# A change to a kernel

A Trainium2 kernel in raw Bass. Each change is traced through the code before it is run; then its result is given, and at the end why.

## The inputs

From the reference program:

~~~python
D_MODEL = 2048
BATCH = 1
SEQ = 256
DEPTH = 1
CONV_DIM = D_MODEL
CONV_WIDTH = 3
GDN_K_HEADS = 16
GDN_V_HEADS = 32
GDN_K_DIM = D_MODEL // GDN_K_HEADS
GDN_V_DIM = D_MODEL // GDN_V_HEADS
GDN_QK_WIDTH = GDN_K_HEADS * GDN_K_DIM
GDN_V_WIDTH = GDN_V_HEADS * GDN_V_DIM
GDN_CONV_WIDTH = 4
GDN_CHUNK = 64
FOX_HEADS = 16
FOX_DIM = D_MODEL // FOX_HEADS
FOX_WIDTH = FOX_HEADS * FOX_DIM
Q_BLOCK = 128
D_FF = 4 * D_MODEL
LN_EPS = 1e-5
NORM_EPS = 1e-6
DEEPNORM_ALPHA = (2 * DEPTH) ** 0.25
DEEPNORM_BETA = (8 * DEPTH) ** -0.25
SPLIT_SIZES = (CONV_DIM, CONV_DIM, CONV_DIM,
               GDN_QK_WIDTH, GDN_QK_WIDTH, GDN_V_WIDTH, GDN_V_WIDTH,
               GDN_V_HEADS, GDN_V_HEADS,
               FOX_WIDTH, FOX_WIDTH, FOX_WIDTH, FOX_HEADS,
               D_MODEL, D_MODEL, D_MODEL)
IN_WIDTH = sum(SPLIT_SIZES)
kernel_name = 'hybrid_conv_gdn_fox_gated_merge_deepnorm_adaln'
~~~

The reference program's inputs, by name, type and shape:

~~~text
x: float32 [1, 256, 2048]
c: float32 [1, 2048]
w_ada: float32 [1, 2048, 12288]
b_ada: float32 [1, 12288]
w_in: float32 [1, 2048, 26704]
conv_w: float32 [1, 3, 2048]
gdn_conv_w: float32 [1, 4, 6144]
gdn_a_log: float32 [1, 32]
gdn_dt_bias: float32 [1, 32]
gdn_norm_w: float32 [1, 64]
fox_f_bias: float32 [1, 16]
w_branch_a: float32 [1, 2048, 2048]
w_branch_b: float32 [1, 2048, 2048]
w_branch_c: float32 [1, 2048, 2048]
w_o: float32 [1, 2048, 2048]
ln1_g: float32 [1, 2048]
ln1_b: float32 [1, 2048]
w_ff1: float32 [1, 2048, 8192]
w_ff2: float32 [1, 8192, 2048]
ln2_g: float32 [1, 2048]
ln2_b: float32 [1, 2048]
~~~

## The kernel

This version passes the check below. Parts that the changes do not touch are left out, as marked.

~~~python
import concourse.bass as bass
from concourse import mybir
from contextlib import ExitStack
import math
F32 = mybir.dt.float32
F32R = mybir.dt.float32r
ALU = mybir.AluOpType
ACT = mybir.ActivationFunctionType
P = 128
S = 256
MT = S // P
D = 2048
KT = D // P
NC = 512
NCH = D // NC
BPC = NC // P
UK = 2
UPJ = KT // UK
RAWS = 4
PARTS = 4
LEAD = 3
U2 = 4
DFF = 4 * D
# ... lines 24 to 32 left out
TAPS_A, TAPS_G = 3, 4
LN_EPS, NORM_EPS = 1e-5, 1e-6
LOG_TERMS = 8
ALPHA = 2.0 ** 0.25
BIG = 1e30
NMOD = 6 * NCH
NMOD_FIRST = 2 * NCH
# ... lines 40 to 51 left out
MODS = 2
MMODS = NMOD - NMOD_FIRST - MODS * NCH
MAIN_RAW = MAIN_UNITS + MODS * UPJ
MOD_AFTER = (5, 7, 9, 11, 13, 15, 18, 21, 45, 47, 49, 51, 53, 55, 57, 60)
MERGES = 3 * NCH
MERGE_UNITS = MERGES * 2 * UPJ
# ... lines 58 to 60 left out
R_MERGE = R_MAIN + NCH * MAIN_RAW
R_OUT = R_MERGE + MERGE_UNITS + MMODS * UPJ
R_FF = R_OUT + NCH * UPJ
J_MERGE = NCH * len(MAIN_JOBS)
J_OUT = J_MERGE + 3 * NCH * 2
J_FF = J_OUT + NCH
FFQ = DFF // D
FF_JOBS = 2 * NCH
# ... lines 69 to 71 left out
AT_W, AT_D = (86, 91), (88, 93)
AT_Y, AT_Z, AT_X, AT_O = (95, 102), (96, 103), (98, 105), (99, 106)
AT_KS, AT_FK = 100, 108
# ... lines 75 to 80 stand in the diff
        g, half = divmod(n, 2)
        for m in range(UPJ):
            if half == 0 and g and m == UPJ // 2:
# ... lines 84 to 103 left out
def plain_place(u):
# ... lines 105 to 107 left out
        self.sem, self.per, self.made = sem, per, 0
    def value(self, i, k):
        return i * self.per + k
class Order:
    def __init__(self, eng, sem):
        self.eng, self.sem, self.base, self.i, self.pad, self.n, self.last = eng, sem, 0, 0, 0, 0, None
    def begin(self, i, pad):
        self.i, self.pad, self.n, self.last = i, pad, 0, None
    def do(self, ins, sig=None, k=None):
        if sig is None:
            self.n += 1
            ins.then_inc(self.sem, 1)
            self.last = (self.sem, self.i * self.pad + (self.base + self.n))
        else:
            sig.made += 1
            ins.then_inc(sig.sem, 1)
            self.last = (sig.sem, sig.value(self.i, k))
    def do_count(self, ins, sem, value):
        ins.then_inc(sem, 1)
        self.last = (sem, value)
    def after(self):
        if self.last is not None:
            self.eng.wait_ge(self.last[0], self.last[1])
            self.last = None
    def end(self, passes=1):
        assert self.n <= self.pad, (self.n, self.pad)
        self.after()
        if self.n:
            self.eng.wait_ge(self.sem, self.i * self.pad + (self.base + self.n))
        if self.pad > self.n:
            self.eng.sem_inc(self.sem, self.pad - self.n)
        self.base += passes * self.pad
        self.i = 0
def layer_program(nc, x, c, w_ada, b_ada, w_in, conv_w, gdn_conv_w, gdn_a_log, gdn_dt_bias,
# ... lines 142 to 144 left out
    with ctx:
# ... lines 146 to 157 left out
        w_hi = sb("w_hi", [P, PARTS, UK, NC], F32R)
        w_lo = sb("w_lo", [P, PARTS, UK, NC], F32R)
        u_hi = sb("u_hi", [P, KT, S], F32R)
        u_lo = sb("u_lo", [P, KT, S], F32R)
# ... lines 162 to 169 left out
        FQ = sb("FQ", [P, BPC, S])
        FK = sb("FK", [P, BPC, S])
# ... lines 172 to 174 left out
        TT = sb("TT", [P, KPC, QH, P])
# ... lines 176 to 184 left out
        VB = [VC[:, h, :].rearrange("p (t r c) -> p t r c", t=MT, r=2) for h in range(KPC)]
# ... lines 186 to 214 left out
        cur_cwa = sb("cur_cwa", [P, TAPS_A, BPC])
        eps_b = sb("eps_b", [P, 3])
# ... lines 217 to 239 left out
        z_hi = sb("z_hi", [P, KT, S], F32R, at=tmp_at)
        z_lo = sb("z_lo", [P, KT, S], F32R, at=tmp_at + 16384)
        merged = sb("merged", [P, MT, D], at=tmp_at + 32768)
        sig = sb("sig", [P, MT, NC], at=tmp_at + 49152)
        gated = sb("gated", [P, MT, NC], at=tmp_at + 53248)
        x1 = sb("x1", [P, MT, D], at=y_at)
        xr = sb("xr", [P, MT, D], at=y_at + 16384)
        gate_b = sb("gate_b", [P, D], at=y_at + 32768)
        u2_ring = sb("u2_ring", [P, U2, NC], at=y_at + 32768)
        ln_g = sb("ln_g", [P, D], at=y_at + 40960)
        ln_b = sb("ln_b", [P, D], at=tmp_at + 49152)
        gate2_b = sb("gate2_b", [P, D], at=tmp_at + 32768)
        ff_part = sb("ff_part", [P, MT, NC], at=tmp_at + 32768 + 8192)
        stats = sb("stats", [P, MT, NCH, 6], at=tmp_at + 57344)
        aggr = sb("aggr", [P, MT, 2], at=tmp_at + 57344 + 256)
        rstd = sb("rstd", [P, MT], at=tmp_at + 57344 + 288)
# ... lines 256 to 259 left out
        acc = [ctx.enter_context(nc.psum_tensor(f"acc{p}", [P, MT, NC], F32)) for p in range(2)]
        bank = [ctx.enter_context(nc.psum_tensor(f"bank{p}", [P, NC], F32)) for p in range(4)]
# ... lines 262 to 264 left out
        raw_free, hi_ready, lo_ready, units_used = (
            signal(n) for n in ("raw_free", "hi_ready", "lo_ready", "units_used"))
        acc_free = [signal(f"acc_free{p}") for p in range(2)]
        own = {n: ctx.enter_context(nc.semaphore(f"{n}_order")) for n in ("act", "dve", "pool")}
        met = {n: signal(f"{n}_met") for n in ("pe", "act", "dve", "pool")}
        c_in, x_in, p_in, g_in, ws_in, ln_in, stored, slots_granted, beta_out, beta_in, decay_out = (
            signal(n) for n in ("c_in", "x_in", "p_in", "g_in", "ws_in", "ln_in", "stored", "slots_granted",
# ... lines 272 to 275 left out
        N = {}
        for name, per in dict(
# ... lines 278 to 284 stand in the diff
                d_made=4, decay_made=4, kk_done=4, low_made=4, it_masked=4, tt_zero=1, yn_zero=1,
                inv_made=1, t_turned=2 * len(LEVELS), w_done=4 * len(LEVELS), w_made=4 * len(LEVELS),
                d_done=4 * len(LEVELS), tt_made=4 * len(LEVELS), vb_made=4,
                y_done=4 * MT, yn_made=4 * MT, z_done=4 * MT, r_made=4 * MT, x_done=4 * MT, vn_made=4 * MT,
                vs_made=4, s_made=4, ks_done=4, r1_made=4, qs_made=4, in_done=4 * MT, o0_made=4, o1_made=4,
# ... lines 290 to 296 stand in the diff
                macc_full=1, mcol_full=1, mod_full=1).items():
            N[name] = signal(name, per)
# ... lines 299 to 303 left out
        w_ff1_t = w_ff1[0].rearrange("(k p) n -> p k n", p=P)
# ... lines 305 to 323 left out
        def job_wait(eng, j):
            eng.wait_ge(units_used.sem, j * UPJ + (PARTS + UPJ))
        @block.sync
        def _(sp):
            def load(r, rl, src, k0, col):
                if not isinstance(col, int):
                    col = sp.snap(col)
                if not isinstance(k0, int):
                    k0 = sp.snap(k0)
                sp.wait_ge(raw_free.sem, r + 1)
                if isinstance(r, int) and RAWS <= r < len(FIRST) + RAWS:
                    kind, n, m = FIRST[r - RAWS]
                    if kind == "m":
                        sp.wait_ge(N["raw_summed"].sem, n * UPJ + m + 1)
                sp.sem_inc(slots_granted.sem, 1)
                sp.dma_start(raw[:, rl % RAWS, :, :], src[:, bass.ds(k0, UK), bass.ds(col, NC)]
                             ).then_inc(raw_ready[rl % RAWS].sem, 16)
# ... lines 341 to 379 left out
            with sp.Fori(0, NCH // 2) as i:
                for u in range(2 * UPJ):
                    load(i * (2 * UPJ) + (R_OUT + u), u, w_o_t, UK * (u % UPJ), i * (2 * NC) + u // UPJ * NC)
            with sp.Fori(0, FFQ) as q:
                for j in range(FF_JOBS):
                    for u in range(UPJ):
                        r = q * (FF_JOBS * UPJ) + (R_FF + j * UPJ + u)
                        if j < NCH:
# ... lines 388 to 395 stand in the diff
            sp.wait_ge(stored.sem, 16 * MT)
        @block.gpsimd
        def _(pool):
            o = Order(pool, own["pool"])
            g = nc.gpsimd
            o.begin(0, 60)
            o.do(g.memset(ident[:, :], 0.0))
# ... lines 403 to 463 left out
        def _(act):
            o = Order(act, own["act"])
            a = nc.scalar
            def activate(dst, src, func, name=None, k=None, **kw):
                o.do(a.activation(dst, src, func, **kw), N[name] if name else None, k)
            def hi_unit(n, u, r, rl):
                act.wait_ge(raw_ready[rl % RAWS].sem, r)
                act.wait_ge(units_used.sem, n + 1)
                a.activation(w_hi[:, u % PARTS, :, :], raw[:, rl % RAWS, :, :], ACT.Copy).then_inc(hi_ready.sem, 1)
            def slots(i, units, unit0, raws, raw0, place, count):
                def one():
                    s = count[0]
                    count[0] += 1
                    if s % 2 and s // 2 < units:
                        u = s // 2 + LEAD
                        rl = place(u)
                        hi_unit(i * units + (unit0 + u), u, i * (16 * raws // RAWS) + 16 * ((raw0 + rl) // RAWS + 1), rl)
                def go_on(times=1):
                    for _ in range(times):
                        one()
                return go_on
# ... lines 485 to 495 left out
            act.dma_start(rows[0:TAPS_A * KT, 3, :], conv_w[0].rearrange("w (r p) -> (w r) p", p=P)).then_inc(p_in.sem, 16)
            for at, n, src in ((0, VH, gdn_a_log), (VH, VH, gdn_dt_bias), (2 * VH, FH, fox_f_bias)):
                act.dma_start(gpar[:, at:at + n], src[0].partition_broadcast(P)).then_inc(g_in.sem, 16)
            act.dma_start(norm_w[:, :], gdn_norm_w[0].partition_broadcast(P)).then_inc(g_in.sem, 16)
# ... lines 500 to 524 left out
            for group in range(FIRST_GROUPS):
                act.wait_ge(N["mod_first"].sem, group + 1)
                for g in (2 * group, 2 * group + 1):
                    k = 2 * g
                    activate(uT[:, k, :], uT[:, k, :], ACT.Identity, "u_even", g + 1,
                             scale=mod[:, KT + k:KT + k + 1], bias=mod[:, k:k + 1])
# ... lines 531 to 541 left out
            for i in range(NCH):
# ... lines 543 to 550 left out
                def take_job(i, job, dst, func=ACT.Copy):
                    job_wait(act, i * len(MAIN_JOBS) + job)
                    o.do_count(a.activation(dst, acc[job % 2][:, :, :], func),
                               acc_free[job % 2].sem, i * (len(MAIN_JOBS) // 2) + (job // 2 + 2))
                def take_last(i):
                    act.wait_ge(N["c_turned"].sem, N["c_turned"].value(i, 2))
# ... lines 557 to 566 left out
                def load_decay():
                    for t in range(MT):
                        src = decay_d[t, i * VPC:(i + 1) * VPC, :].rearrange("(h r) c -> h (r c)", r=2)
                        act.dma_start(IT[:, :, 2 * t:2 * t + 2, :].rearrange("p h r c -> p h (r c)"),
                                      src.partition_broadcast(P)).then_inc(decay_in.sem, 16)
# ... lines 572 to 574 left out
                if i:
                    to(1)
                    take_last(i - 1)
                    act.wait_ge(N["c_turned"].sem, N["c_turned"].value(i - 1, 3))
# ... lines 579 to 594 left out
                if i == 0:
# ... lines 596 to 599 left out
                    act.wait_ge(N["beta_turned"].sem, 1)
                    activate(beta_T[0:VH, :, :], bank[0][0:VH, 0:MT * P].rearrange("p (m c) -> p m c", m=MT), ACT.Copy, scale=-1.0)
                    act.wait_ge(N["sums_done"].sem, 1)
# ... lines 603 to 611 left out
                    act.wait_ge(N["decay_left"].sem, 1)
# ... lines 613 to 729 left out
                for f in range(KPC):
                    for t in range(MT):
                        s_ = SC[:, f, t * P:(1 + 2 * t) * P]
                        activate(s_, s_, ACT.Copy, *(("prob_made", 1) if (f, t) == (KPC - 1, MT - 1) else ()),
                                 scale=fmax[:, 1, MT * f + t:MT * f + t + 1])
# ... lines 735 to 742 left out
                wait("c_turned", 1)
# ... lines 744 to 749 left out
                o.end(NCH if i == NCH - 1 else 0)
            o.begin(0, 4)
            take_last(NCH - 1)
            o.end()
            meet(act, "act", 1, o)
# ... lines 755 to 760 stand in the diff
                o.begin(0, 10)
                if b:
                    job_wait(act, J_MERGE + 2 * NCH * b - 1)
                hi_split(z_hi, yT[b], "y_hi", 4 * b + 1)
                o.end()
                o.begin(0, 10)
                for i in range(NCH):
                    g = b * NCH + i
                    while count[0] < g * 4 * UPJ + KT + 1:
                        next_slot()
                    j = J_MERGE + 2 * g
# ... lines 772 to 813 stand in the diff
                next_slot = slots(i, FF_JOBS * UPJ, J_FF * UPJ, FF_JOBS * UPJ, R_FF, plain_place, count)
                if i == 0:
                    for g in range(KT // 2):
# ... lines 817 to 819 left out
                            act.wait_ge(N["u2_lo"].sem, g - U2 + 1)
                        activate(u2(g, 0), bank[k % 4][:, 0:S], ACT.Identity, "u2_even", g + 1,
# ... lines 822 to 827 stand in the diff
                    o.end()
                    o.begin(0, 60)
                for j in range(NCH):
                    while count[0] < (j + 1) * KT:
                        next_slot()
                    job_wait(act, i * FF_JOBS + (J_FF + j))
                    if j:
                        act.wait_ge(N["h_turned"].sem, N["h_turned"].value(i, j))
                    o.do_count(a.activation(stage[:, :, :], acc[j % 2][:, :, :], ACT.Relu),
                               acc_free[j % 2].sem, i * (FF_JOBS // 2) + ((J_FF + j) // 2 + 2))
# ... lines 838 to 840 left out
                    act.wait_ge(N["h_turned"].sem, N["h_turned"].value(i, j + 1))
                    for h in range(2):
# ... lines 843 to 856 stand in the diff
            o = Order(dve, own["dve"])
            v = nc.vector
            def tt(dst, in0, in1, op, name=None, k=None):
                o.do(v.tensor_tensor(dst, in0, in1, op), N[name] if name else None, k)
            def ts(dst, in0, s1, s2, op0, op1=ALU.bypass, name=None, k=None):
                o.do(v.tensor_scalar(dst, in0, s1, s2, op0, op1), N[name] if name else None, k)
            def stt(dst, in0, scalar, in1, op0, op1, name=None, k=None):
                o.do(v.scalar_tensor_tensor(dst, in0, scalar, in1, op0, op1), N[name] if name else None, k)
            def copy(dst, src, name=None, k=None):
                o.do(v.tensor_copy(dst, src), N[name] if name else None, k)
            def lo_unit(n, u, rl):
                dve.wait_ge(hi_ready.sem, n + 1)
                dve.wait_ge(units_used.sem, n + 1)
                v.tensor_tensor(w_lo[:, u % PARTS, :, :], raw[:, rl % RAWS, :, :], w_hi[:, u % PARTS, :, :],
                                ALU.subtract).then_inc(lo_ready.sem, 1)
                dve.wait_ge(lo_ready.sem, n + 1)
# ... lines 873 to 885 left out
            def slots(i, units, unit0, raws, raw0, place, count):
                def one():
                    s = count[0]
                    count[0] += 1
                    if s % 2 and s // 2 < units:
                        u = s // 2 + LEAD
                        rl = place(u)
                        lo_unit(i * units + (unit0 + u), u, rl)
                        m = mod_after(u) if place is raw_place and u < MAIN_UNITS else None
                        if place is merge_place:
                            m = merge_mod_after(u)
                            if m is not None:
                                n = m // UPJ
                                if m % UPJ == 0 and n >= 2:
                                    dve.wait_ge(N["mcol_full"].sem, n - 1)
                                rl += 1
                                mod_unit(m % UPJ, 16 * ((raw0 + rl) // RAWS + 1), rl, macc[:, n % 2, :])
                                if m % UPJ == UPJ - 1:
                                    dve.sem_inc(N["macc_full"].sem, 1)
                        elif m is not None:
                            n = m // UPJ
                            if m % UPJ == 0 and (i or n >= 2):
                                dve.wait_ge(N["mcol_done"].sem, N["mcol_done"].value(i, n - 1))
                            rl += 1
                            mod_unit(m % UPJ, i * (16 * raws // RAWS) + 16 * ((raw0 + rl) // RAWS + 1), rl, macc[:, n % 2, :])
                            if m % UPJ == UPJ - 1:
                                dve.sem_inc(N["macc_ready"].sem, 1)
                def go_on(times=1):
                    for _ in range(times):
                        one()
                return go_on
# ... lines 917 to 964 left out
            for i in range(NCH):
# ... lines 966 to 997 left out
                def small_sums():
                    dve.wait_ge(N["sums_in"].sem, 1)
# ... lines 1000 to 1013 left out
                def taps(dst, srcs, w, ntap, sig_name, sig_k, between=0, first=0):
                    for n in range(first, ntap):
                        o.after()
                        for b in range(BPC):
                            tap = ntap - 1 - n
                            last = n == ntap - 1 and b == BPC - 1
                            args = (sig_name, sig_k) if last else (None, None)
                            if n == 0:
                                ts(dst[:, b, :], srcs(b), w(b, tap), None, ALU.mult, name=args[0], k=args[1])
                            else:
                                stt(dst[:, b, n:S], srcs(b)[:, 0:S - n], w(b, tap), dst[:, b, n:S], ALU.mult, ALU.add, *args)
                        next_slot(between)
# ... lines 1026 to 1031 left out
                def make_ya(i, count):
                    dve.wait_ge(N["c_turned"].sem, N["c_turned"].value(i, 3))
# ... lines 1034 to 1051 left out
                def take_heads():
                    dve.wait_ge(N["heads_made"].sem, 1)
# ... lines 1054 to 1130 left out
                for n, l in enumerate(LEVELS):
# ... lines 1132 to 1139 left out
                    for h in range(KPC):
                        wait("d_done", 4 * n + h + 1)
                        dst = second_halves(TT[:, h, :, :], l)
# ... lines 1143 to 1147 left out
                for t in range(MT):
                    to(AT_Z[t] + 1)
                    for h in range(KPC):
                        wait("z_done", 4 * t + h + 1)
                        for r in range(2):
                            dst = VB[h][low_rows, t, r, :]
                            stt(dst, bank[h][low_rows, r_cols(3 * P, r)], cur[low_rows, 2, t, 2 * h + r:2 * h + r + 1], dst,
                                ALU.mult, ALU.add, *(("r_made", 4 * t + h + 1) if r else ()))
                    if t == 0:
# ... lines 1157 to 1162 left out
                        for h in range(KPC):
                            wait("ks_done", h + 1)
                            for r in range(2):
                                dst = VB[h][:, 1, r, :]
# ... lines 1167 to 1211 left out
                for h in range(2):
                    for q in range(2):
                        copy(yT[2][:, bass.ds(i * BPC + 2 * h + q, 1), :].rearrange("p a b -> p (a b)"), bank[2 * h + q][:, 0:S],
                             *(("yc_made", 1) if (h, q) == (1, 1) else ()))
                to(AT_CH + 1)
                wait("cc_made", 1)
                wait("c_turned", 2)
                o.after()
# ... lines 1220 to 1226 stand in the diff
            make_ya(NCH - 1, NCH)
            o.end()
            meet(dve, "dve", 1, o)
            o.begin(0, 160)
            count = [0]
            next_slot = slots(0, MERGE_UNITS, J_MERGE * UPJ, 0, R_MERGE, merge_place, count)
            def merge_to(slot):
                while count[0] < slot:
                    next_slot()
                    n, at = divmod(count[0] - 6, MERGE_COLUMNS)
                    if at == 0 and 0 < n <= MMODS or count[0] == MERGE_UNITS * UK:
                        n = n - 1 if at == 0 else MMODS - 1
# ... lines 1239 to 1250 stand in the diff
                    dve.wait_ge(acc_free[0].sem, j // 2 + 2)
                    mg = merged[:, :, i * NC:(i + 1) * NC]
                    if b:
                        o.do_count(v.tensor_tensor(gated[:, :, :], sig[:, :, :], acc[1][:, :, :], ALU.mult), acc_free[1].sem, j // 2 + 2)
                        o.after()
                        o.do_count(v.tensor_tensor(mg, mg, gated[:, :, :], ALU.add), N["merged_made"].sem, g + 1)
                    else:
                        o.do_count(v.tensor_tensor(mg, sig[:, :, :], acc[1][:, :, :], ALU.mult), acc_free[1].sem, j // 2 + 2)
# ... lines 1259 to 1268 stand in the diff
            ts(scale2, scale2, 1.0, None, ALU.add)
            o.after()
            tt(lnc[:, :, :], lnc[:, :, :], scale2.unsqueeze(1).broadcast_to([P, 2, KT]), ALU.mult)
            o.after()
            tt(lnc[:, 1, :], lnc[:, 1, :], mod[:, 3 * KT:4 * KT], ALU.add)
            o.after()
            ts(ln_g[:, :], ln_g[:, :], ALPHA, None, ALU.mult)
# ... lines 1276 to 1309 stand in the diff
            for i in range(FFQ):
                if i:
                    o.begin(i, 20)
                count = [0]
                next_slot = slots(i, FF_JOBS * UPJ, J_FF * UPJ, FF_JOBS * UPJ, R_FF, plain_place, count)
                if i == 0:
                    for g in range(KT // 2):
                        k = 2 * g + 1
                        dve.wait_ge(N["xhat_turned"].sem, k + 1)
                        if g >= U2:
                            dve.wait_ge(N["u2_lo"].sem, g - U2 + 1)
# ... lines 1321 to 1326 stand in the diff
                    o.after()
                    for n in range(2 * NCH):
                        next_slot(2)
                        cols = slice(n // 2 * NC, (n // 2 + 1) * NC)
                        if n % 2 == 0:
                            tt(xr[:, :, cols], x1[:, :, cols], ln_g[:, cols].unsqueeze(1).broadcast_to([P, MT, NC]), ALU.mult)
# ... lines 1333 to 1338 left out
                for j in range(NCH):
                    while count[0] < (j + 1) * KT:
# ... lines 1341 to 1343 left out
                    dve.wait_ge(N["h_hi"].sem, N["h_hi"].value(i, j + 1))
                    for h in range(2):
# ... lines 1346 to 1351 stand in the diff
                    cols = slice((j - NCH) * NC, (j - NCH + 1) * NC)
                    gb = gate2_b[:, cols].unsqueeze(1).broadcast_to([P, MT, NC])
                    o.after()
                    o.do_count(v.tensor_tensor(ff_part[:, :, :], acc[j % 2][:, :, :], gb, ALU.mult), acc_free[j % 2].sem,
                               i * (FF_JOBS // 2) + ((J_FF + j) // 2 + 2))
                    o.after()
                    tt(xr[:, :, cols], xr[:, :, cols], ff_part[:, :, :], ALU.add)
# ... lines 1359 to 1369 stand in the diff
            o.after()
        @block.tensor
        def _(pe):
            t_ = nc.tensor
            def mm(dst, lhsT, rhs, start=True, stop=True):
                return t_.matmul(dst, lhsT, rhs, start=start, stop=stop)
            def turn(dst, src):
                return t_.transpose(dst, src, ident[:, :])
            def k_tile(n, u, q, dst, j, left):
                k = UK * (u % UPJ) + q
                hi, lo = left
                if q == 0:
                    pe.wait_ge(lo_ready.sem, n + 1)
                if k == 0:
                    pe.wait_ge(acc_free[dst].sem, j)
                sl = u % PARTS
                for m in range(MT):
                    ms = slice(m * P, (m + 1) * P)
                    mm(acc[dst][:, m, :], hi[:, k, ms], w_hi[:, sl, q, :], k == 0, False)
                    mm(acc[dst][:, m, :], hi[:, k, ms], w_lo[:, sl, q, :], False, False)
# ... lines 1390 to 1395 stand in the diff
                    count[0] += 1
                    if s < 2 * units:
                        job = s // KT
                        k_tile(i * units + (unit0 + s // 2), s // 2, s % 2, job % 2,
                               i * (units // UPJ // 2) + (unit0 // UPJ + job) // 2 + 1, left(job, s))
                def go_on(times=1):
                    for _ in range(times):
                        one()
                return go_on
            pe.sem_inc(units_used.sem, PARTS)
            pe.sem_inc(acc_free[0].sem, 1)
            pe.sem_inc(acc_free[1].sem, 1)
# ... lines 1408 to 1425 left out
            def first_unit(n, m):
# ... lines 1427 to 1431 left out
                mm(acc[1][0:1, n % 2, :], c_act[:, k:k + 1], raw[:, r % RAWS, 1, :], m == 0, m == UPJ - 1).then_inc(N["raw_summed"].sem, 1)
# ... lines 1433 to 1475 left out
            def small_sums():
                pe.wait_ge(N["logs_made"].sem, 1)
                pe.wait_ge(N["beta_made"].sem, 1)
                for m in range(MT):
                    last = turn(bank[0][0:VH, m * P:(m + 1) * P], heads[:, 2, m, :])
                last.then_inc(N["beta_turned"].sem, 1)
# ... lines 1482 to 1488 left out
                mm(bank[1][:, at + FH:at + 2 * FH], upper[:, :], sm2[:, 1, 2 * VH:NSM], False, True).then_inc(N["sums_done"].sem, 1)
            for i in range(NCH):
# ... lines 1491 to 1494 left out
                def wait_taken(i, job):
                    pe.wait_ge(acc_free[job % 2].sem, i * (len(MAIN_JOBS) // 2) + (job // 2 + 2))
# ... lines 1497 to 1519 left out
                if i:
                    pe.wait_ge(N["ya_made"].sem, i)
# ... lines 1522 to 1524 left out
                if i:
                    pe.wait_ge(N["ch_made"].sem, i)
# ... lines 1527 to 1628 left out
                for h in range(KPC):
                    wait("s_made", h + 1)
                    wait("o0_made", h + 1)
                    mm(bank[h][:, 3 * P:4 * P], KC[:, h, P:2 * P], ST[h]).then_inc(N["ks_done"].sem, 1)
# ... lines 1633 to 1688 left out
            def merge_left(job, s):
                if job % 2 == 0:
                    return u_hi, u_lo
# ... lines 1692 to 1699 stand in the diff
                    pe.wait_ge(N["mod_full"].sem, n - 3)
                for b in range(BPC):
# ... lines 1702 to 1717 stand in the diff
                        pe.wait_ge(N["gate_made"].sem, NCH)
                    for b in range(BPC):
# ... lines 1720 to 1732 stand in the diff
                pe.wait_ge(N["xhat_made"].sem, k // BPC + 1)
                if k >= 4:
                    pe.wait_ge(N["u2_odd" if k % 2 else "u2_even"].sem, k // 2 - 1)
                for m in range(MT):
                    last = turn(bank[k % 4][:, m * P:(m + 1) * P], x1[:, m, k * P:(k + 1) * P])
# ... lines 1738 to 1740 left out
            for i in range(FFQ):
                count = [0]
                def ff_left(job, s):
                    if i == 0 and job == 0 and s % 2 == 0:
                        pe.wait_ge(N["u2_lo"].sem, s // 2 + 1)
                    if job < NCH:
                        return u_hi, u_lo
                    if job == NCH and s % 2 == 0:
                        pe.wait_ge(N["h_lo"].sem, N["h_lo"].value(i, (s - NCH * KT) // 2 + 1))
                    return z_hi, z_lo
                next_slot = slots(i, FF_JOBS * UPJ, J_FF * UPJ, count, ff_left)
                if i == 0:
                    for k in range(6, KT):
# ... lines 1754 to 1759 stand in the diff
                        next_slot(2)
                        pe.wait_ge(N["squared"].sem, N["squared"].value(i, j + 1))
                        for b in range(BPC):
                            for m in range(MT):
                                last = turn(bank[2 * (j % 2) + b // 2][:, (b % 2) * S + m * P:(b % 2) * S + (m + 1) * P],
# ... lines 1765 to 1781 left out
~~~

## The check

Each version is built for the chip and then run in the instruction-level simulator with its race detector on. The run must end, and the outputs must be finite and agree with the reference within bounds. A version can fail by a data race, a semaphore race, a deadlock, NaN or inf, wrong values, a read of memory that it has not written, or a refusal by the build. The simulator fills memory that was never written with NaN and refuses most reads of bytes that still belong to an earlier tile. The race detector takes semaphore waits and drains, with what follows from them, as order. Queue order serves between TensorE's matmuls and transposes, except in the row-tile case below; on another engine it does not order a compute instruction's write after an earlier compute instruction's read, whatever the distance. It also counts as data races, when nothing orders them, two engines on one PSUM bank and 32-partition quadrant, reads included; two matmuls from different row tiles of one tiling mode into one bank and quadrant; and two Pool instructions in which different Q7 cores both read or both write the same 16 partitions, the cores being counted from each operand's start partition. A wait on an engine's compute instruction covers its earlier compute instructions. Most reads of SBUF or PSUM bytes last written under another tensor's name are refused, padding included.

## Change 1, to the kernel above

~~~diff
--- before.py
+++ after.py
@@ -75,6 +75,7 @@
 AT_SCORES, AT_YB, AT_PROB, AT_YC, AT_CC, AT_CH = 114, 122, 132, 136, 139, 146
 SLOTS = 2 * MAIN_UNITS
 BETA_UNIT = 24
+AT_HALF = NCH * KT - PARTS * UK
 AT_SMALL, AT_SUMS = KT + 1, 36
 def first_units():
     for n in range(NMOD_FIRST):
@@ -278,7 +279,7 @@
                 ident_made=1, masks_made=1, c_turned_in=1, c_made=1, x_turned=1, x_copied=1, rows_turned=1, rows_in=1,
                 macc_first=1, mcol_first=1, mod_first=1, raw_summed=1, row_in=1, u_even=1, u_odd=1,
                 u_hi_made=1, u_lo_made=1, small_done=1, small_in=1, small_neg=1, small_exp=1, small_sp=1, logs_made=1,
-                beta_made=1, beta_turned=1, sums_done=1, sums_in=1, decay_left=1, heads_made=1, ln_var=1, ln_rstd=1, out_made=1,
+                beta_made=1, beta_turned=1, sums_done=1, sums_in=1, decay_left=1, heads_made=1, ln_var=1, ln_root=1, half_done=1, out_made=1,
                 macc_ready=MODS, mcol_done=MODS, mod_made=MODS,
                 turned=3, taps_in=1, tap_made=3, conv_made=3, silu_made=3, sq_made=1, ssq_done=1, rn_made=1, qk_made=1,
                 tok_done=2, k_tok_in=1, v_tok_in=1,
@@ -290,7 +291,7 @@
                 osq_made=MT, rms_in=1, rms_out=1, rms_used=1, yb_tok=MT, yb_turned=1, yb_made=1,
                 f_turned=2, f_made=2, cum_done=1, bias_made=1, scores_done=1, fmax_made=1,
                 scored=1, fexp_made=1, finv_made=1, prob_made=1, prob_turned=1, probT_made=1, yc_done=1, yc_made=1,
-                c_turned=3, cc_made=1, ch_made=1, conv3_made=1, ya_made=1,
+                c_turned=3, cc_made=1, ch_made=1, ya_made=1,
                 y_hi=1, y_lo=1, z_turned=1, z_hi_made=1, z_lo_made=1, gate_done=1, gate_made=1,
                 merged_made=1, xhat_made=1, xhat_turned=1, u2_even=1, u2_odd=1, u2_hi=1, u2_lo=1,
                 base_made=1, squared=NCH, h_turned=NCH, h_hi=NCH, h_lo=UPJ,
@@ -388,8 +389,6 @@
                             load(r, u, w_ff1_t, UK * u, q * D + j * NC)
                         else:
                             load(r, u, w_ff2_t, q * KT + UK * u, (j - NCH) * NC)
-            for u in range(LEAD):
-                load(R_FF + FFQ * FF_JOBS * UPJ + u, u, w_ff1_t, UK * u, 0)
             for m in range(MT):
                 sp.wait_ge(N["out_made"].sem, m + 1)
                 sp.dma_start(out[0, m * P:(m + 1) * P, :], x1[:, m, :]).then_inc(stored.sem, 16)
@@ -755,6 +754,9 @@
             def hi_split(dst, src, name, first):
                 for n in range(4):
                     activate(dst[:, 4 * n:4 * n + 4, :], src[:, 4 * n:4 * n + 4, :], ACT.Copy, name, first + n)
+            def take_merged(n):
+                act.wait_ge(N["z_turned"].sem, n + 1)
+                activate(u_hi[:, 2 * n:2 * n + 2, :], bank[n % 4][:, :].rearrange("p (a b) -> p a b", a=2), ACT.Copy, "z_hi_made", n + 1)
             count = [0]
             next_slot = slots(0, MERGE_UNITS, J_MERGE * UPJ, 0, R_MERGE, merge_place, count)
             for b in range(3):
@@ -772,42 +774,52 @@
                     job_wait(act, j)
                     act.wait_ge(acc_free[1].sem, j // 2 + 1)
                     o.do_count(a.activation(sig[:, :, :], acc[0][:, :, :], ACT.Sigmoid), acc_free[0].sem, j // 2 + 2)
+                    if g == MERGES - 1:
+                        for n in range(6):
+                            while count[0] < g * 4 * UPJ + KT + 2 * n + 3:
+                                next_slot()
+                            take_merged(n)
                     while count[0] < (g + 1) * 4 * UPJ:
                         next_slot()
                 o.end()
             act.wait_ge(N["y_lo"].sem, 3 * 4)
             act.dma_start(x1[:, :, :], x[0].rearrange("(m p) n -> p m n", p=P)).then_inc(ln_in.sem, 16)
             act.dma_start(ln_g[:, :], ln1_g[0].partition_broadcast(P)).then_inc(ln_in.sem, 16)
-            o.begin(0, 40)
-            for n in range(8):
-                act.wait_ge(N["z_turned"].sem, n + 1)
-                activate(z_hi[:, 2 * n:2 * n + 2, :], bank[n % 4][:, :].rearrange("p (a b) -> p a b", a=2), ACT.Copy, "z_hi_made", n + 1)
+            o.begin(0, 100)
+            count = [0]
+            next_slot = slots(0, NCH * UPJ, J_OUT * UPJ, 0, R_OUT, plain_place, count)
+            def out_to(slot):
+                while count[0] < slot:
+                    next_slot()
+            out_to(5)
+            for n in (6, 7):
+                take_merged(n)
             act.wait_ge(N["merged_made"].sem, 3 * NCH)
             act.dma_start(ln_b[:, :], ln1_b[0].partition_broadcast(P)).then_inc(ln_in.sem, 16)
+            out_to(9)
             def gate_rows(which, dst):
                 for n in range(NCH):
                     act.wait_ge(N["gate_done"].sem, which * NCH + n + 1)
                     activate(dst[:, n * NC:(n + 1) * NC], bank[n][:, :], ACT.Copy, "gate_made", which * NCH + n + 1)
             gate_rows(0, gate_b)
-            o.end()
-            with act.Fori(0, NCH // 2) as i:
-                count = [0]
-                next_slot = slots(i, 2 * UPJ, J_OUT * UPJ, 2 * UPJ, R_OUT, plain_place, count)
-                while count[0] < 4 * UPJ:
-                    next_slot()
-            def ln_scale(which):
-                act.wait_ge(N["ln_var"].sem, (which + 1) * MT)
-                activate(rstd[:, :], aggr[:, :, 1], ACT.Ln, bias=eps_b[:, 2:3])
-                o.after()
-                activate(rstd[:, :], rstd[:, :], ACT.Exp, "ln_rstd", which + 1, scale=-0.5)
-            o.begin(0, 60)
+            out_to(AT_HALF)
             gate_rows(1, gate2_b)
-            ln_scale(0)
+            out_to(AT_HALF + 2)
+            def root(which, m):
+                act.wait_ge(N["ln_var"].sem, which * MT + m + 1)
+                activate(rstd[:, m:m + 1], aggr[:, m, 1:2], ACT.Sqrt, "ln_root", which * MT + m + 1, bias=eps_b[:, 2:3])
+            for m in range(MT):
+                root(0, m)
+            out_to(AT_HALF + 4)
             def make_hi(g):
                 act.wait_ge(N["u2_even"].sem, g + 1)
                 act.wait_ge(N["u2_odd"].sem, g + 1)
                 activate(u_hi[:, 2 * g:2 * g + 2, :], u2(g, 2), ACT.Copy, "u2_hi", g + 1)
             for i in range(FFQ):
+                if i == 1:
+                    act.wait_ge(N["base_made"].sem, 1)
+                    act.dma_start(ln_g[:, :], ln2_g[0].partition_broadcast(P)).then_inc(ln_in.sem, 16)
+                    act.dma_start(ln_b[:, :], ln2_b[0].partition_broadcast(P)).then_inc(ln_in.sem, 16)
                 if i:
                     o.begin(i, 60)
                 count = [0]
@@ -822,6 +834,8 @@
                                  scale=lnc[:, 0, k:k + 1], bias=lnc[:, 1, k:k + 1])
                         if g:
                             make_hi(g - 1)
+                        if 0 < g <= 2:
+                            out_to(AT_HALF + 2 * g + 2)
                         if g >= 2:
                             next_slot(2)
                     make_hi(KT // 2 - 1)
@@ -843,14 +857,12 @@
                         activate(z_hi[:, 4 * j + 2 * h:4 * j + 2 * h + 2, :],
                                  bank[2 * (j % 2) + h][:, :].rearrange("p (a b) -> p a b", a=2), ACT.Copy,
                                  *(("h_hi", j + 1) if h else ()))
-                while count[0] < FF_JOBS * KT:
+                while count[0] < FF_JOBS * KT - (2 * LEAD if i == FFQ - 1 else 0):
                     next_slot()
                 o.end(FFQ if i == FFQ - 1 else 0)
-            act.wait_ge(N["base_made"].sem, 1)
-            act.dma_start(ln_g[:, :], ln2_g[0].partition_broadcast(P)).then_inc(ln_in.sem, 16)
-            act.dma_start(ln_b[:, :], ln2_b[0].partition_broadcast(P)).then_inc(ln_in.sem, 16)
-            o.begin(0, 20)
-            ln_scale(1)
+            o.begin(0, 8)
+            for m in range(MT):
+                root(1, m)
             o.end()
         @block.vector
         def _(dve):
@@ -1220,7 +1232,7 @@
                 for h in range(2):
                     c2 = FQ[:, 2 * h:2 * h + 2, :].rearrange("p a b -> p (a b)")
                     tt(c2, c2, bank[2 + h][:, :], ALU.mult, *(("ch_made", 1) if h else ()))
-                taps(FK, lambda b: FQ[:, b, :], lambda b, tap: cur_cwa[:, tap, b:b + 1], TAPS_A, "conv3_made", 1)
+                taps(FK, lambda b: FQ[:, b, :], lambda b, tap: cur_cwa[:, tap, b:b + 1], TAPS_A, None, None)
                 to(SLOTS)
                 o.end(NCH if i == NCH - 1 else 0)
             o.begin(0, 4)
@@ -1239,12 +1251,20 @@
                         k = (NMOD - MMODS + n) * BPC
                         dve.wait_ge(N["mcol_full"].sem, n + 1)
                         tt(mod[:, k:k + BPC], bank[n % 4][:, 0:BPC], bada[:, k:k + BPC], ALU.add, "mod_full", n + 1)
+            def lower_merged(n):
+                dve.wait_ge(N["z_hi_made"].sem, n + 1)
+                tt(u_lo[:, 2 * n:2 * n + 2, :].rearrange("p a b -> p (a b)"), bank[n % 4][:, :],
+                   u_hi[:, 2 * n:2 * n + 2, :].rearrange("p a b -> p (a b)"), ALU.subtract, "z_lo_made", n + 1)
             for b in range(3):
                 for n in range(4):
                     dve.wait_ge(N["y_hi"].sem, 4 * b + n + 1)
                     tt(z_lo[:, 4 * n:4 * n + 4, :], yT[b][:, 4 * n:4 * n + 4, :], z_hi[:, 4 * n:4 * n + 4, :], ALU.subtract, "y_lo", 4 * b + n + 1)
                 for i in range(NCH):
                     g = b * NCH + i
+                    if g == MERGES - 1:
+                        for n in range(6):
+                            merge_to(g * 4 * UPJ + KT + 2 * n + 4)
+                            lower_merged(n)
                     merge_to((g + 1) * 4 * UPJ)
                     j = J_MERGE + 2 * g
                     job_wait(dve, j + 1)
@@ -1259,10 +1279,15 @@
                         o.after()
                         dve.sem_inc(N["merged_made"].sem, 1)
             o.end()
-            for n in range(8):
-                dve.wait_ge(N["z_hi_made"].sem, n + 1)
-                tt(z_lo[:, 2 * n:2 * n + 2, :].rearrange("p a b -> p (a b)"), bank[n % 4][:, :],
-                   z_hi[:, 2 * n:2 * n + 2, :].rearrange("p a b -> p (a b)"), ALU.subtract, "z_lo_made", n + 1)
+            count = [0]
+            next_slot = slots(0, NCH * UPJ, J_OUT * UPJ, 0, R_OUT, plain_place, count)
+            def out_to(slot):
+                while count[0] < slot:
+                    next_slot()
+            out_to(5)
+            for n in (6, 7):
+                lower_merged(n)
+            out_to(9)
             dve.wait_ge(ln_in.sem, 16 * 3)
             o.begin(0, 8)
             scale2 = mod[:, 4 * KT:5 * KT]
@@ -1276,34 +1301,46 @@
             ts(ln_b[:, :], ln_b[:, :], ALPHA, None, ALU.mult)
             o.end()
             dve.wait_ge(N["gate_made"].sem, NCH)
-            with dve.Fori(0, NCH // 2) as i:
-                o.begin(i, 8)
-                count = [0]
-                next_slot = slots(i, 2 * UPJ, J_OUT * UPJ, 2 * UPJ, R_OUT, plain_place, count)
-                for j in range(2):
-                    while count[0] < (j + 1) * KT:
-                        next_slot()
-                    job_wait(dve, i * 2 + (J_OUT + j))
-                    cols = bass.ds(i * (2 * NC) + j * NC, NC)
-                    gb = gate_b[:, cols].unsqueeze(1).broadcast_to([P, MT, NC])
-                    o.do_count(v.tensor_tensor(xr[:, :, cols], acc[j][:, :, :], gb, ALU.mult), acc_free[j].sem, i + (J_OUT // 2 + 2))
-                    o.after()
-                    stt(xr[:, :, cols], x1[:, :, cols], ALPHA, xr[:, :, cols], ALU.mult, ALU.add)
-                    o.after()
-                    for m in range(MT):
-                        o.do(v.bn_stats(stats[:, m, bass.ds(i * 2 + j, 1), :].rearrange("p a b -> p (a b)"), xr[:, m, cols]))
-                    o.after()
-                o.end(NCH // 2)
-            o.begin(0, 60)
-            def ln_statistics(which):
+            o.begin(0, 200)
+            def normalise(which, m, cols):
+                o.do(v.bn_stats(stats[:, m, NCH - 1, :], xr[:, m, cols]))
+                o.after()
+                o.do(v.bn_aggr(aggr[:, m, :], stats[:, m, :, :].rearrange("p a b -> p (a b)")), N["ln_var"], which * MT + m + 1)
+                dve.wait_ge(N["ln_root"].sem, which * MT + m + 1)
+                o.do(v.reciprocal(rstd[:, m:m + 1], rstd[:, m:m + 1]))
+                o.after()
+            def xhat(m, n):
+                ts(x1[:, m, n * NC:(n + 1) * NC], xr[:, m, n * NC:(n + 1) * NC], aggr[:, m, 0:1], rstd[:, m:m + 1],
+                   ALU.subtract, ALU.mult, *(("xhat_made", n + 1) if m else ()))
+            for j in range(NCH - 1):
+                out_to((j + 1) * KT)
+                job_wait(dve, J_OUT + j)
+                cols = slice(j * NC, (j + 1) * NC)
+                gb = gate_b[:, cols].unsqueeze(1).broadcast_to([P, MT, NC])
+                o.do_count(v.tensor_tensor(xr[:, :, cols], acc[j % 2][:, :, :], gb, ALU.mult), acc_free[j % 2].sem, j // 2 + J_OUT // 2 + 2)
+                o.after()
+                stt(xr[:, :, cols], x1[:, :, cols], ALPHA, xr[:, :, cols], ALU.mult, ALU.add)
+                o.after()
                 for m in range(MT):
-                    o.do(v.bn_aggr(aggr[:, m, :], stats[:, m, :, :].rearrange("p a b -> p (a b)")), N["ln_var"], which * MT + m + 1)
-                dve.wait_ge(N["ln_rstd"].sem, which + 1)
-            ln_statistics(0)
-            for n in range(NCH):
-                for m in range(MT):
-                    ts(x1[:, m, n * NC:(n + 1) * NC], xr[:, m, n * NC:(n + 1) * NC], aggr[:, m, 0:1], rstd[:, m:m + 1],
-                       ALU.subtract, ALU.mult, *(("xhat_made", n + 1) if m else ()))
+                    o.do(v.bn_stats(stats[:, m, j, :], xr[:, m, cols]))
+                o.after()
+            out_to(AT_HALF + 2)
+            cols = slice((NCH - 1) * NC, NCH * NC)
+            for m in range(MT):
+                if m:
+                    job_wait(dve, J_OUT + NCH - 1)
+                    o.do_count(v.tensor_tensor(xr[:, m, cols], acc[1][:, m, :], gate_b[:, cols], ALU.mult), acc_free[1].sem,
+                               (NCH - 1) // 2 + J_OUT // 2 + 2)
+                else:
+                    dve.wait_ge(N["half_done"].sem, 1)
+                    tt(xr[:, m, cols], acc[1][:, m, :], gate_b[:, cols], ALU.mult)
+                o.after()
+                stt(xr[:, m, cols], x1[:, m, cols], ALPHA, xr[:, m, cols], ALU.mult, ALU.add)
+                o.after()
+                normalise(0, m, cols)
+                for n in range(2 if m else NCH):
+                    xhat(m, n)
+            out_to(AT_HALF + 4)
             def make_lo(g):
                 dve.wait_ge(N["u2_hi"].sem, g + 1)
                 tt(u_lo[:, 2 * g:2 * g + 2, :], u2(g, 2), u_hi[:, 2 * g:2 * g + 2, :], ALU.subtract, "u2_lo", g + 1)
@@ -1321,6 +1358,9 @@
                         ts(u2(g, 1), bank[k % 4][:, 0:S], lnc[:, 0, k:k + 1], lnc[:, 1, k:k + 1], ALU.mult, ALU.add, name="u2_odd", k=g + 1)
                         if g:
                             make_lo(g - 1)
+                        if 0 < g <= 2:
+                            xhat(1, g + 1)
+                            out_to(AT_HALF + 2 * g + 4)
                         if g >= 2:
                             next_slot(2)
                     make_lo(KT // 2 - 1)
@@ -1346,6 +1386,8 @@
                         tt(z_lo[:, 4 * j + 2 * h:4 * j + 2 * h + 2, :].rearrange("p a b -> p (a b)"), bank[2 * (j % 2) + h][:, :],
                            z_hi[:, 4 * j + 2 * h:4 * j + 2 * h + 2, :].rearrange("p a b -> p (a b)"), ALU.subtract, "h_lo", 2 * j + h + 1)
                 for j in range(NCH, FF_JOBS):
+                    if i == FFQ - 1 and j == FF_JOBS - 1:
+                        break
                     while count[0] < (j + 1) * KT:
                         next_slot()
                     job_wait(dve, i * FF_JOBS + (J_FF + j))
@@ -1359,11 +1401,23 @@
                     o.after()
                     for m in range(MT):
                         o.do(v.bn_stats(stats[:, m, j - NCH, :], xr[:, m, cols]))
+                if i == FFQ - 1:
+                    while count[0] < FF_JOBS * KT - 2 * LEAD:
+                        next_slot()
                 o.end(FFQ if i == FFQ - 1 else 0)
             o.begin(0, 60)
-            ln_statistics(1)
             dve.wait_ge(ln_in.sem, 16 * 5)
+            cols = slice((NCH - 1) * NC, NCH * NC)
             for m in range(MT):
+                if m:
+                    job_wait(dve, J_FF + FFQ * FF_JOBS - 1)
+                else:
+                    dve.wait_ge(N["half_done"].sem, 2)
+                tt(ff_part[:, m, :], acc[1][:, m, :], gate2_b[:, cols], ALU.mult)
+                o.after()
+                tt(xr[:, m, cols], xr[:, m, cols], ff_part[:, m, :], ALU.add)
+                o.after()
+                normalise(1, m, cols)
                 stt(xr[:, m, :], xr[:, m, :], aggr[:, m, 0:1], ln_g[:, :], ALU.subtract, ALU.mult)
                 o.after()
                 stt(x1[:, m, :], xr[:, m, :], rstd[:, m:m + 1], ln_b[:, :], ALU.mult, ALU.add, "out_made", m + 1)
@@ -1390,6 +1444,23 @@
                     last = mm(acc[dst][:, m, :], lo[:, k, ms], w_hi[:, sl, q, :], False, k == KT - 1)
                 if q == UK - 1:
                     last.then_inc(units_used.sem, 1)
+            def last_units(n, dst, left):
+                hi, lo = left
+                for m in range(MT):
+                    ms = slice(m * P, (m + 1) * P)
+                    for v in range(PARTS):
+                        if m == 0:
+                            pe.wait_ge(lo_ready.sem, n + v + 1)
+                        sl = (n + v) % PARTS
+                        for q in range(UK):
+                            k = KT + (v - PARTS) * UK + q
+                            mm(acc[dst][:, m, :], hi[:, k, ms], w_hi[:, sl, q, :], False, False)
+                            mm(acc[dst][:, m, :], hi[:, k, ms], w_lo[:, sl, q, :], False, False)
+                            last = mm(acc[dst][:, m, :], lo[:, k, ms], w_hi[:, sl, q, :], False, k == KT - 1)
+                        if m == MT - 1:
+                            last.then_inc(units_used.sem, 1)
+                    if m == 0:
+                        last.then_inc(N["half_done"].sem, 1)
             def slots(i, units, unit0, count, left):
                 def one():
                     s = count[0]
@@ -1692,8 +1763,23 @@
                 if s % 4 == 0:
                     pe.wait_ge(N["y_lo"].sem, 4 * (job // (2 * NCH)) + s % KT // 4 + 1)
                 return z_hi, z_lo
+            def turn_merged(n):
+                pe.wait_ge(N["merged_made"].sem, 2 * NCH + n // 2 + 1)
+                if n >= 4:
+                    pe.wait_ge(N["z_lo_made"].sem, n - 3)
+                for q in range(2):
+                    k = 2 * n + q
+                    for m in range(MT):
+                        last = turn(bank[n % 4][:, q * S + m * P:q * S + (m + 1) * P], merged[:, m, k * P:(k + 1) * P])
+                last.then_inc(N["z_turned"].sem, 1)
             next_slot = slots(0, MERGE_UNITS, J_MERGE * UPJ, count, merge_left)
             for n in range(MMODS):
+                if n == MMODS - 1:
+                    pe.wait_ge(N["mod_full"].sem, n)
+                    for t in range(6):
+                        next_slot((MERGES - 1) * 4 * UPJ + KT + 2 * t + 2 - count[0])
+                        turn_merged(t)
+                    pe.wait_ge(N["z_lo_made"].sem, 4)
                 next_slot(min((n + 1) * MERGE_COLUMNS + 4, MERGE_UNITS * UK - 2) - count[0])
                 pe.wait_ge(N["macc_full"].sem, n + 1)
                 if n >= 4:
@@ -1702,16 +1788,6 @@
                     last = mm(bank[n % 4][:, b:b + 1], macc[:, n % 2, b * P:(b + 1) * P], ones[:, 0:1])
                 last.then_inc(N["mcol_full"].sem, 1)
             next_slot(MERGE_UNITS * UK - count[0])
-            pe.wait_ge(N["mod_full"].sem, MMODS)
-            for n in range(8):
-                pe.wait_ge(N["merged_made"].sem, 2 * NCH + n // 2 + 1)
-                if n >= 4:
-                    pe.wait_ge(N["z_lo_made"].sem, n - 3)
-                for q in range(2):
-                    k = 2 * n + q
-                    for m in range(MT):
-                        last = turn(bank[n % 4][:, q * S + m * P:q * S + (m + 1) * P], merged[:, m, k * P:(k + 1) * P])
-                last.then_inc(N["z_turned"].sem, 1)
             def gate_rows(which, at):
                 for n in range(NCH):
                     if which:
@@ -1720,13 +1796,21 @@
                         k = at + n * BPC + b
                         last = mm(bank[n][:, b * P:(b + 1) * P], mod[:, k:k + 1].broadcast_to([P, P]), ident[:, :])
                     last.then_inc(N["gate_done"].sem, 1)
+            count = [0]
+            def out_left(job, s):
+                if job == 0 and s % 2 == 0:
+                    pe.wait_ge(N["z_lo_made"].sem, s // 2 + 1)
+                return u_hi, u_lo
+            next_slot = slots(0, NCH * UPJ, J_OUT * UPJ, count, out_left)
+            next_slot(4)
+            pe.wait_ge(N["mod_full"].sem, MMODS)
+            for n in (6, 7):
+                turn_merged(n)
+            next_slot(4)
             pe.wait_ge(N["z_lo_made"].sem, 8)
             gate_rows(0, 2 * KT)
-            with pe.Fori(0, NCH // 2) as i:
-                count = [0]
-                next_slot = slots(i, 2 * UPJ, J_OUT * UPJ, count, lambda job, s: (z_hi, z_lo))
-                for _ in range(4 * UPJ):
-                    next_slot()
+            next_slot(AT_HALF - count[0])
+            last_units((J_OUT + NCH) * UPJ - PARTS, 1, (u_hi, u_lo))
             gate_rows(1, 5 * KT)
             pe.wait_ge(N["gate_made"].sem, 2 * NCH)
             def turn_xhat(k):
@@ -1754,6 +1838,10 @@
                         next_slot()
                         turn_xhat(k)
                 for j in range(FF_JOBS):
+                    if i == FFQ - 1 and j == FF_JOBS - 1:
+                        next_slot(FF_JOBS * KT - PARTS * UK - count[0])
+                        last_units((J_FF + FFQ * FF_JOBS) * UPJ - PARTS, 1, (z_hi, z_lo))
+                        break
                     while count[0] < (j + 1) * KT:
                         next_slot()
                     if j < NCH:
~~~

### Trace

1. The diff in order.
- Constants: `AT_HALF = NCH * KT - PARTS * UK` = 64 - 8 = 56.
- Signals: `ln_root` and `half_done` added; `ln_rstd` and `conv3_made` dropped.
- SP: the last `LEAD` = 3 look-ahead loads removed.
- ScalarE: `take_merged` (banks 0-3 into `u_hi`) moves partly into the last merge; the output projection is unrolled through `out_to`, with `gate_rows(1, gate2_b)` inside it; Sqrt replaces Ln/Exp; the second LN loads move to `i == 1`; the final slots are cut by 6.
- VectorE: `lower_merged` into `u_lo`; unrolled output jobs; the last job split by m; `normalise`, `xhat`.
- TensorE: `last_units`, `turn_merged`, `out_left`, and the order slots, `last_units`, `gate_rows(1, 5 * KT)`.

2. Removed loads. Do the cut slots still make every unit in the last feed-forward pass? The bound is 128 - 6 = 122, so the last odd slot is s = 121, giving `u = s // 2 + LEAD` = 63. A pass has 8 * 8 = 64 units, and 63 is the last. No consumer remains for the three removed loads.

3. Last merge, g = 11. Does `take_merged` overwrite `u_hi` while TensorE reads it? Even jobs return `u_hi, u_lo`, so job 22 is the last reader. ScalarE passes `job_wait(act, j)` for job 22 first, and VectorE's `u_lo` write follows through `z_hi_made`. Closed by `act.wait_ge(N["z_turned"].sem, n + 1)` after that job wait.

4. Can that interleaving lock? Slots count from the start of g = 11. TensorE has run 18 + 2t before `turn_merged(t)`, so its last tile is 17 + 2t, in unit 8 + t. ScalarE at count 19 + 2n has made up to u = 8 + n + 3 = 11 + n, so the tiles are fed. VectorE runs to 20 + 2n, making lo of unit 12 + n, which needs ScalarE's slot 19 + 2n, after `take_merged(n)`. That needs only turn n, whose tiles are supplied. The ring wait for unit 12 + n asks that unit 8 + n be used, and tile 17 + 2n finishes it. At t = 4, `z_lo_made` >= 1 comes from `lower_merged(0)`. For t = 0 to 5, `merged_made` is needed up to 8 + 2 + 1 = 11, met by g = 10. No cycle here. MERGE_COLUMNS is left out, so the exact slot of each mod column cannot be fixed.

5. Banks at that point. Turns 0-5 use banks 0, 1, 2, 3, 0, 1, and the last mod column (n = 7) uses bank 3. It is preceded by `pe.wait_ge(N["z_lo_made"].sem, 4)`, so bank 3 has been read. Turn 7 returns to bank 3 after `mod_full` >= 8. Ordered.

6. Opening of the output projection. TensorE runs tiles 0-3 (units 0, 1), with `out_left` asking `z_lo_made` 1 and 2, already made. ScalarE's `out_to(5)` makes units 3 and 4, then takes turns 6 and 7, whose `merged_made` need is 12, supplied by VectorE before its own `out_to(5)`. TensorE runs tiles 4-7 (units 2, 3). ScalarE's `out_to(9)` makes units 5 and 6; unit 6 needs unit 2 used, which tile 5 gives. Then `gate_rows(0)` follows on both engines. The sequence advances.

7. Middle of the output projection. With 32 units, odd slot s makes unit s // 2 + 3; units 0, 1, 2 came from the last merge slots (u = 191 + 3 = 194 is output unit 2). At s = 31 unit 18 is made, while TensorE's tile 31 is unit 15. The lead is three units, as the ring of `PARTS` = 4 allows.

8. End of the output projection on ScalarE. The lines are `out_to(AT_HALF)`, `gate_rows(1, gate2_b)`, `out_to(AT_HALF + 2)`. After 56 slots the last odd slot is s = 55, so the newest unit is 27 + 3 = 30. Unit 31 belongs to s = 57, reached only in `out_to(58)`. Between them stands `act.wait_ge(N["gate_done"].sem, which * NCH + n + 1)`, first value 5.

9. The same place on TensorE. `next_slot(AT_HALF - count[0])` runs tiles up to 55, finishing unit 27. Then `last_units((J_OUT + NCH) * UPJ - PARTS, 1, (u_hi, u_lo))` starts at n = J_OUT * 8 + 28. For m = 0 it waits `lo_ready` >= n + v + 1 for v = 0 to 3; at v = 3 that is J_OUT * 8 + 32, the lo half of output unit 31. `gate_rows(1, 5 * KT)` is issued only after that call, and its `last.then_inc(N["gate_done"].sem, 1)` is the only increment that lifts `gate_done` above 4.

10. Can unit 31's lo arrive by another path? `lo_unit` waits `hi_ready.sem, n + 1`, and `hi_ready` is incremented in `hi_unit` on ScalarE alone. VectorE's `out_to(AT_HALF + 2)` reaches s = 57 and stops at that wait. Does ring space matter? Unit 31 needs unit 27 used, which is true, so space is not what holds it. Does k_tile's counting hide an offset in `lo_ready`? It waits n + 1 for unit n, the same numbering. The cycle is: ScalarE waits for `gate_done` 5; TensorE must pass `last_units`; that needs lo of unit 31; VectorE needs hi of unit 31; ScalarE issues it after `gate_rows(1)`. The Trainium skill's PSUM page states that ScalarE's queue is strict FIFO, so a later ScalarE instruction cannot come forward past the blocked one.

11. Remaining places, briefly. The feed-forward tail has no such wait before unit 63: ScalarE completes 122 slots before `root(1, m)`, and VectorE makes unit 63's lo before waiting `half_done` 2. `normalise` waits `ln_root` after `ln_var`, and its reciprocal works on `rstd` column m alone. `xhat` for m = 1 signals `xhat_made` n + 1 in order. `eps_b`'s contents are on unseen lines.

12. Ranking. The cycle of steps 8-10 needs no particular timing: at 56 slots unit 31 is unmade on every schedule. It is met before the layer-norm and feed-forward changes run, and nothing earlier traced to a failure. The forecast is a hang in the output projection.

Verdict before the run: it deadlocks (chance of passing: 3 in 100).

### Result

The version deadlocked.

~~~text
DeadlockException: Deadlock detected!
simulate(): machine quiescent with 44 timeline(s) still parked — deadlock:
  core 0 I-12382: parked on SemWait { wait: SyncWait { sync_type: semaphore, id: 105, ant_name: Some("hi_ready"), wait_mode: sem_ge_imm, wait_value: Some(544), wait_reg: None }, receive_overhead_ns: 11 }
  core 0 I-23152: parked on SemWait { wait: SyncWait { sync_type: semaphore, id: 106, ant_name: Some("lo_ready"), wait_mode: sem_ge_imm, wait_value: Some(544), wait_reg: None }, receive_overhead_ns: 29 }
~~~

## Trying a fix

Steps 8 to 10 found it: VectorE's `hi_ready` 544 and TensorE's `lo_ready` 544 are output unit 31, so `J_OUT` is 64; ScalarE's line is cut. Step 11 missed a second fault: the feed-forward `out_to` calls use the rebound `count` and `next_slot`, skipping output slots 60 to 63.

~~~diff
--- before.py
+++ after.py
@@ -803,6 +803,4 @@
                     activate(dst[:, n * NC:(n + 1) * NC], bank[n][:, :], ACT.Copy, "gate_made", which * NCH + n + 1)
             gate_rows(0, gate_b)
-            out_to(AT_HALF)
-            gate_rows(1, gate2_b)
             out_to(AT_HALF + 2)
             def root(which, m):
@@ -811,5 +809,6 @@
             for m in range(MT):
                 root(0, m)
-            out_to(AT_HALF + 4)
+            out_to(NCH * KT)
+            gate_rows(1, gate2_b)
             def make_hi(g):
                 act.wait_ge(N["u2_even"].sem, g + 1)
@@ -835,6 +834,4 @@
                         if g:
                             make_hi(g - 1)
-                        if 0 < g <= 2:
-                            out_to(AT_HALF + 2 * g + 2)
                         if g >= 2:
                             next_slot(2)
@@ -1341,5 +1338,5 @@
                 for n in range(2 if m else NCH):
                     xhat(m, n)
-            out_to(AT_HALF + 4)
+            out_to(NCH * KT)
             def make_lo(g):
                 dve.wait_ge(N["u2_hi"].sem, g + 1)
@@ -1361,5 +1358,4 @@
                         if 0 < g <= 2:
                             xhat(1, g + 1)
-                            out_to(AT_HALF + 2 * g + 4)
                         if g >= 2:
                             next_slot(2)
~~~

ScalarE now makes unit 31 before any wait on `gate_done`, and both roots precede `gate_rows(1, gate2_b)`, so `last_units` can finish. Both engines then run all 64 output slots before `count` is rebound, which makes feed-forward units 0 to 2; by then units 28 to 30 are used, so the ring has room. TensorE still waits for `gate_made` 8 before `turn_xhat`. The remaining risk lies in left-out lines and in races that the deadlock hid. Chance of passing: 84 in 100.

The patched version passed the check.

The pass fits both cures: unit 31 is made before the wait for `gate_done` 5, and output slots 60 to 63 run under their own `count`. The forecast before that run said too much in two places. The waits for `gate_done` 1 to 4, in `gate_rows(0, gate_b)`, still come before unit 31; TensorE raises those counts before `last_units`. And it is unit 31, not the place of the roots, that lets `last_units` finish. No run tested the hunks apart, and the patched version was not run on a chip. The patch cures both faults but gives up the overlap of those four slots with the opening of the feed-forward loop. A separate counter and a separate slot function for `out_to` in each engine should keep it, with ScalarE's bound raised from 62 to 64.

## Why change 1 failed

The code decides: each queue issues in order, so a wait must not stand in front of work that the awaited increment itself needs. The Trainium skill's page on hangs names unsatisfiable semaphore waits as a cause, so a chip would hang too. Before the change the `act.Fori` loop ran all output slots ahead of `gate_rows(1, gate2_b)`.

The second fault follows from Python: a nested function looks up `count` and `next_slot` when it is called, not when it is defined. Before the change these slots ran inline, while both names still belonged to them.

The trace in hindsight. The trace's forecast of a hang in the output projection was right. Steps 8 to 10 decided it, and they hold. Step 11 looked briefly and did not reach the rebinding of `count` and `next_slot` under `out_to`, nor ScalarE's bound of 62. The failing run settles that the program gets through the merge interleaving of step 4, whose mod-column slots rested on the unprinted `MERGE_COLUMNS`, and the openings of step 6. The feed-forward tail of step 11 and the contents of `eps_b` lay behind the hang; the patched version passes with both.

To carry over. When a wait is set between two runs of a producer's slots, compute the newest unit made before it and check that nothing on the way to the awaited increment needs a later unit. When a helper reads rebindable names such as `count`, check what they hold at each later call.
